# A change to a kernel

A Trainium2 kernel in Tile for eight cores. Each change is traced through the code before it is run; then its result is given, and at the end why.

## The inputs

From the reference program:

~~~python
D_MODEL = 2048
BATCH = 1
SEQ = 512
DEPTH = 1
CHUNK = 64
FOX_HEADS = 8
FOX_HEAD_DIM = 128
FOX_WIDTH = FOX_HEADS * FOX_HEAD_DIM
Q_BLOCK = 128
FORGET_BIAS_INIT = 3.0
POOL_WINDOWS = (2, 4, 8, 16)
POOL_GROUPS = len(POOL_WINDOWS)
POOL_WIDTH = 1024
POOL_GROUP_DIM = POOL_WIDTH // POOL_GROUPS
N_BRANCHES = 2
IN_SPLITS = (
    FOX_WIDTH,
    2 * FOX_WIDTH,
    3 * FOX_WIDTH,
    3 * FOX_WIDTH + FOX_HEADS,
    3 * FOX_WIDTH + FOX_HEADS + POOL_WIDTH,
)
IN_COLS = 3 * FOX_WIDTH + FOX_HEADS + POOL_WIDTH + N_BRANCHES * D_MODEL
PEER_HEADS = 8
PEER_KEYS = 128
PEER_EXPERTS = PEER_KEYS * PEER_KEYS
PEER_QUERY_DIM = 256
PEER_HALF = PEER_QUERY_DIM // 2
PEER_TOPK = 16
PEER_TOKEN_BLOCK = 128
RMS_EPS = 1e-6
kernel_name = "hybrid_fox_pool_peer_block"
_drawn_inputs = setup_float32
def setup_float32(seed: int = 0) -> dict:
    key = jax.random.key(0)
    ks = jax.random.split(key, 20)
    f32 = jnp.float32
    def nrm(k, shape, std):
        return jax.random.normal(k, shape, f32) * std
    return {
        "x": nrm(ks[0], (BATCH, SEQ, D_MODEL), 1.0),
        "norm1_g": 1.0 + nrm(ks[1], (DEPTH, D_MODEL), 0.02),
        "w_in": nrm(ks[2], (DEPTH, D_MODEL, IN_COLS), D_MODEL ** -0.5),
        "forget_bias": FORGET_BIAS_INIT + nrm(ks[3], (DEPTH, FOX_HEADS), 0.5),
        "q_norm_g": 1.0 + nrm(ks[4], (DEPTH, FOX_HEAD_DIM), 0.02),
        "k_norm_g": 1.0 + nrm(ks[5], (DEPTH, FOX_HEAD_DIM), 0.02),
        "pool_group_w": nrm(ks[6], (DEPTH, POOL_GROUPS, POOL_GROUP_DIM, POOL_GROUP_DIM),
                            POOL_GROUP_DIM ** -0.5),
        "pool_scale": 1.0 + nrm(ks[7], (DEPTH, POOL_WIDTH), 0.02),
        "w_branch_attn": nrm(ks[8], (DEPTH, FOX_WIDTH, D_MODEL), FOX_WIDTH ** -0.5),
        "w_branch_pool": nrm(ks[9], (DEPTH, POOL_WIDTH, D_MODEL), POOL_WIDTH ** -0.5),
        "w_out": nrm(ks[10], (DEPTH, D_MODEL, D_MODEL), D_MODEL ** -0.5),
        "norm2_g": 1.0 + nrm(ks[11], (DEPTH, D_MODEL), 0.02),
        "peer_w_query": nrm(ks[12], (DEPTH, D_MODEL, PEER_HEADS * PEER_QUERY_DIM), D_MODEL ** -0.5),
        "peer_sub_keys_1": nrm(ks[13], (DEPTH, PEER_HEADS, PEER_KEYS, PEER_HALF), PEER_HALF ** -0.5),
        "peer_sub_keys_2": nrm(ks[14], (DEPTH, PEER_HEADS, PEER_KEYS, PEER_HALF), PEER_HALF ** -0.5),
        "peer_expert_u": nrm(ks[15], (DEPTH, PEER_EXPERTS, D_MODEL), D_MODEL ** -0.5),
        "peer_expert_v": nrm(ks[16], (DEPTH, PEER_EXPERTS, D_MODEL), PEER_HEADS ** -0.5),
    }
def setup_float32(seed=0):
    import zlib
    import numpy as np
    out = dict(_drawn_inputs(seed))
    spreads = {}
    factors = {'norm1_g': 2.707,
     'q_norm_g': 6.212,
     'k_norm_g': 5.889,
     'pool_scale': 9.072,
     'norm2_g': 8.0}
    for name, (base, spread) in spreads.items():
        noise = np.random.default_rng([zlib.crc32(name.encode()), seed]).standard_normal(out[name].shape)
        drawn = base * np.exp(spread * noise) if base else spread * noise
        out[name] = __import__('jax').numpy.asarray(drawn.astype(out[name].dtype))
    for name, factor in factors.items():
        out[name] = (out[name] * factor).astype(out[name].dtype)
    return out
def setup_inputs():
    return {k: jnp.asarray(v).astype(jnp.bfloat16) for k, v in setup_float32(0).items()}
~~~

## The kernel

This version passes the check below. Parts that the changes do not touch are left out, as marked.

~~~python
import ml_dtypes
import numpy as np
import concourse.bass as bass
from concourse import mybir
BF = mybir.dt.bfloat16
F32 = mybir.dt.float32
I32 = mybir.dt.int32
U32 = mybir.dt.uint32
ACT = mybir.ActivationFunctionType
OP = mybir.AluOpType
AX = mybir.AxisListType.X
R8 = [list(range(8))]
C8 = ("core_a", "core_b", "hbm")
EPS = 1e-6
NT = 4
NV = 14
GPACE = 4
LPACE = 3
LAT = 0.2
WINDOWS = (2, 4, 8, 16)
PRIO = {
    "h": 1.0,
    "forget": 1.5,
    "chain": (1.09, 4.6, 4.7, 4.75),
    "x": 1.9,
    "e": 3.51,
    "mv": 7.652,
    "gather": 6.253,
    "prep": 3.99,
    "u": 4.5,
    "p": 3.81,
    "gates": 4.85,
    "a": (4.69, 8.1, 8.2, 8.3),
}
def input_shard_spec():
    return {
        "w_branch_attn": (None, None, C8),
        "w_branch_pool": (None, None, C8),
        "w_out": (None, None, C8),
        "peer_w_query": (None, None, C8),
        "peer_sub_keys_1": (None, C8, None, None),
        "peer_sub_keys_2": (None, C8, None, None),
        "peer_expert_u": (None, C8, None),
        "forget_bias": (None, C8),
    }
# ... lines 46 to 74 left out
class Sched:
    def __init__(self):
        self.free = {}
        self.ev = {}
        self.res = {}
        self.thr = []
        self.lastx = 0.0
        self.n = 0
    def add(self, prio, gen):
        self.n += 1
        t = {"p": prio, "n": self.n, "g": gen, "r": 0.0, "q": None}
        self.thr.append(t)
        self._next(t, None)
    def _next(self, t, val):
        while True:
            try:
                t["q"] = t["g"].send(val)
            except StopIteration:
                self.thr.remove(t)
                return
            val = None
            k = t["q"][0]
            if k == "set":
                self.ev[t["q"][1]] = t["r"]
            elif k == "rel":
                self.res[t["q"][1]].append((t["r"], t["q"][2] if len(t["q"]) > 2 else 0))
            elif k == "prio":
                t["p"] = t["q"][1]
            else:
                return
    def run(self):
        while self.thr:
            moved = False
            for t in sorted(self.thr, key=lambda t: t["p"]):
                k = t["q"][0]
                if k == "w" and t["q"][1] in self.ev:
                    t["r"] = max(t["r"], self.ev[t["q"][1]])
                    self._next(t, None)
                    moved = True
                    break
                if k == "acq" and self.res[t["q"][1]]:
                    pool = self.res[t["q"][1]]
                    tok = min(pool)
                    pool.remove(tok)
# ... lines 119 to 138 left out
            k, c = t["q"][0], t["q"][1]
            dma = self.free.get("DMA", 0.0)
            if k == "X":
                self.free[e] = st + 0.2
                end = max(dma, st + 0.6) + c
                self.free["DMA"] = end
                t["r"] = self.lastx = end + 0.8
            elif k == "G":
                self.free[e] = st + 0.97
                end = max(dma, st + 1.2) + c
                self.free["DMA"] = end
                self.ev[t["q"][2]] = end + 1.6
                t["r"] = st + 0.97
            elif k == "LD":
                self.free[e] = st + 0.1
                end = max(dma, st + 0.5) + c
                self.free["DMA"] = end
                self.ev[t["q"][2]] = end + 1.6
                t["r"] = st + 0.1
# ... lines 158 to 162 left out
def kernel(tc, ins, outs):
# ... lines 164 to 168 left out
    V = ins["peer_expert_v"][0]
    E = mybir.EngineType
    from contextlib import ExitStack
    es = ExitStack()
    with es:
        W = es.enter_context(tc.sbuf_pool(name="W", bufs=1))
        T = es.enter_context(tc.sbuf_pool(name="T", bufs=2))
        PS = es.enter_context(tc.psum_pool(name="PS", bufs=1))
        BIG = es.enter_context(tc.sbuf_pool(name="BIG", bufs=1))
        VB = es.enter_context(tc.sbuf_pool(name="VB", bufs=1))
        es.enter_context(tc.manual_schedule(engines={E.PE, E.DVE, E.Activation, E.Pool, E.SP}))
        sch = Sched()
        NB = {"g": 3, "t": 2, "a": 2, "po": 1}
        for k, n in NB.items():
            sch.res[k] = [(0.0, 0)] * n
        def ps(tag, shape, dt=F32, name=None):
            return PS.tile(shape, dt, tag=tag, name=name or tag, bufs=NB[tag])
        cb = W.tile([128, 2688], BF, name="cb")
        cf = W.tile([128, 552], F32, name="cf")
        d_cb = nc.inline_tensor(cb_np, name="cst_bf")
        d_cf = nc.inline_tensor(cf_np, name="cst_f")
        gr = W.tile([48, 128], BF, name="gr")
        wm = BIG.tile([128, 16, 512], BF, name="wm", offset=0)
        wgt = BIG.tile([128, 16, 2, 256], BF, name="wgt", offset=16384)
        hT = [BIG.tile([128, 16, 128], BF, name=f"hT{j}", offset=32768 + 4096 * j) for j in range(NT)]
        xts = [BIG.tile([128, 2048], BF, name=f"xt{j}", offset=49152 + 4096 * j) for j in range(NT)]
        wfl = W.tile([128, 16, 1], BF, name="wfl")
        fb = W.tile([128, 1], BF, name="fb")
        sk = W.tile([128, 2, 128], BF, name="sk")
        wgr = VB.tile([128, 8, 256], BF, name="wgr", offset=0)
        wbp = VB.tile([128, 8, 256], BF, name="wbp", offset=4096)
        xo = VB.tile([128, 4, 256], BF, name="xo", offset=8192)
        wgT = VB.tile([128, 8, 256], BF, name="wgT", offset=12288)
        wba = VB.tile([128, 8, 256], BF, name="wba", offset=32768)
        wp = VB.tile([128, 8, 256], BF, name="wp", offset=36864)
        wo = VB.tile([128, 16, 256], BF, name="wo", offset=40960)
        wq = VB.tile([128, 16, 256], BF, name="wq", offset=49152)
        xw = [W.tile([128, 16, 32], BF, name=f"xw{j}") for j in range(NT)]
        ones_bf = W.tile([128, 1], BF, name="ones_bf")
        ones_f = W.tile([1, 128], F32, name="ones_f")
        gT = W.tile([128, 44], F32, name="gT")
        xTo = W.tile([128, 4, 2, 128], BF, name="xTo")
        kyT = W.tile([128, 2, 128], BF, name="kyT")
        kT = W.tile([128, 512], BF, name="kT")
        vp = [W.tile([128, 256], BF, name=f"vp{j}") for j in range(NT)]
# ... lines 214 to 216 left out
        M = cb[:, 384:1920].rearrange("p (k g t) -> p k g t", k=3, g=4)
# ... lines 218 to 223 left out
        mhalf = W.tile([128, 1], F32, name="mhalf")
        warm = W.tile([128, 1], F32, name="warm")
        loads = []
        def paced(lst, i, pace):
            if i >= pace:
                tc.add_manual_dep(
                    lst[i].ins,
                    lst[i - pace].ins.name,
                    mybir.DependencyInfo(mybir.DependencyClass.Sync, mybir.DependencyReason.DATA),
                    reason="pace",
                )
# ... lines 235 to 243 left out
        def ld_wm(i):
            return (f"wm{i}", 3.1, wm[:, :, 128 * i : 128 * i + 128], w_in[:, :, bass.ds(1024 * i + pid * 128, 128)])
        def ld_pool(g):
            return (
                f"wm{3 + g}",
                0.9,
                wm[:, :, 384 + 32 * g : 416 + 32 * g],
                w_in[:, :, bass.ds(3080 + 256 * g + pid * 32, 32)],
            )
        def ld_gate(s):
            return (f"wgt{s}", 3.2, wgt[:, :, s, :], w_in[:, :, bass.ds(4104 + 2048 * s + pid * 256, 256)])
        LD = [("x0", 1.6, xts[0][:], ins["x"][0, 0:128, :]), ("cb", 0.4, cb[:, 0:384], d_cb[:, 0:384])]
# ... lines 256 to 272 left out
        def load(name, cost, o, i):
            if len(names) >= LPACE:
                yield "w", names[-LPACE]
            yield "LD", cost, name
            names.append(name)
            loads.append(nc.sync.dma_start(out=o, in_=i))
            paced(loads, len(loads) - 1, LPACE)
        def th_load():
            for one in LD:
                if one[0] == "U":
                    slot = yield "acq", "ur"
                    yield from load_u(one[1], slot)
                else:
                    yield from load(*one)
        def rsqrt(dst, src, n, w):
            a = T.tile([128, w], F32, name=f"rsa{w}")
            h = T.tile([128, w], F32, name=f"rsh{w}")
            b = T.tile([128, w], I32, name=f"rsb{w}")
            v = nc.vector
            v.tensor_scalar(out=a[:], in0=src, scalar1=1.0 / n, scalar2=EPS, op0=OP.mult, op1=OP.add)
            v.tensor_scalar(out=h[:], in0=src, scalar1=-0.5 / n, scalar2=-0.5 * EPS, op0=OP.mult, op1=OP.add)
            v.tensor_scalar(out=b[:], in0=a[:].bitcast(I32), scalar1=1, scalar2=None, op0=OP.logical_shift_right)
            v.tensor_scalar(
                out=dst.bitcast(I32), in0=b[:], scalar1=-1.0, scalar2=float(0x5F3759DF), op0=OP.mult, op1=OP.add
            )
            for _ in range(3):
                for i in range(w):
                    y, c = dst[:, i : i + 1], a[:, i : i + 1]
                    v.scalar_tensor_tensor(out=c, in0=y, scalar=h[:, i : i + 1], in1=y, op0=OP.mult, op1=OP.mult)
                for i in range(w):
                    y, c = dst[:, i : i + 1], a[:, i : i + 1]
                    v.scalar_tensor_tensor(out=y, in0=c, scalar=1.5, in1=y, op0=OP.add, op1=OP.mult)
        def exchange(dst, src, repeat=None, rearrange=None):
            with tc.collective(replica_groups=R8, shared_outs=[dst], sems=1) as cc:
                inc = cc.remote_dma_broadcast_einops(
                    dst, src, remote_sem=cc.sems[0], repeat=repeat, rearrange=rearrange
                )
                cc.wait_inc(cc.sems[0], inc, acquire=[dst])
        AG = "R p f -> S p R f"
        for r, n in (
            ("rv", 4), ("sq", 3), ("pay", 3), ("th", 3), ("qk", 2), ("ur", 2), ("hh", 4), ("at", 2), ("y", 2), ("o", 2), ("q", 1), ("e", 1), ("H", 2)
        ):
            sch.res[r] = [(0.0, i) for i in range(n)]
        sch.res["v"] = []
        def th_const():
            yield "POOL", 0.5
            nc.gpsimd.memset(mhalf[:], -0.5)
            nc.gpsimd.memset(ones_bf[:], 1.0)
            nc.gpsimd.memset(ones_f[:], 1.0)
            for j in range(NT):
                nc.gpsimd.memset(xw[j][:], 0.0)
            yield "ACT", 1.4
            nc.scalar.activation(warm[:], mhalf[:], ACT.Exp)
            yield "w", "cb"
            yield "acq", "t"
            yield "PE", 0.1
            gp = ps("t", [128, 42], BF, name="gp")
            nc.tensor.transpose(gp[:], gr[:42, :], ident[:42, :42])
            yield "DVE", 0.2
            nc.vector.tensor_copy(gT[:, 0:42], gp[:])
            nc.vector.scalar_tensor_tensor(
                out=gT[:, 42:43], in0=gT[:, 40:41], scalar=128.0 ** -0.5, in1=gT[:, 41:42], op0=OP.mult, op1=OP.mult
            )
            yield "rel", "t"
            yield "set", "const"
        def th_h(j):
            xt = xts[j]
            yield "w", f"x{j}"
            yield "acq", "hh"
            yield "acq", "sq"
            yield "ACT", 1.9
            junk = T.tile([128, 2048], BF, name="junk", tag="sq", bufs=3)
            ss = T.tile([128, 1], F32, name="ss", bufs=4)
            nc.scalar.activation(junk[:], xt[:], ACT.Square, accum_out=ss[:])
            yield "rel", "sq"
            yield "POOL", 0.7
            r1 = T.tile([128, 1], F32, name="r1", bufs=4)
            ra = T.tile([128, 1], F32, name="ra", bufs=4)
# ... lines 351 to 379 left out
        def th_forget():
# ... lines 381 to 393 left out
            xf = T.tile([128, 4], F32, name="xf", bufs=1)
# ... lines 395 to 397 left out
            ab = T.tile([128, 4], F32, name="ab", bufs=1)
# ... lines 399 to 402 left out
            sp = T.tile([128, 4], F32, name="sp", bufs=1)
# ... lines 404 to 496 left out
        th = {}
        def th_p(j):
            h = hT[j]
            yield "w", f"h{j}"
            yield "w", "wm0"
            yield "w", "wm1"
            yield "acq", "a"
            for d4 in range(0, 16, 8):
                yield "PE", 1.05
                if d4 == 0:
                    mps[j] = ps("a", [128, 256], name=f"stage_p_mp{j}")
                mp = mps[j]
                for dt in range(d4, d4 + 8):
                    nc.tensor.matmul(
                        mp[:], lhsT=h[:, dt, :], rhs=wm[:, dt, 0:256], start=(dt == 0), stop=(dt == 15)
                    )
            yield "set", f"pqk{j}"
            for i in range(2, 7):
                yield "w", f"wm{i}"
            yield "acq", "a"
            for d4 in range(0, 16, 8):
                yield "PE", 1.05
                if d4 == 0:
                    mv = ps("a", [128, 256], name=f"stage_p_mv{j}")
                for dt in range(d4, d4 + 8):
                    nc.tensor.matmul(
                        mv[:], lhsT=h[:, dt, :], rhs=wm[:, dt, 256:512], start=(dt == 0), stop=(dt == 15)
                    )
            yield "set", f"pm{j}"
            yield "ACT", 0.35
            nc.scalar.copy(vp[j][:], mv[:])
            yield "rel", "a"
            yield "set", f"vp{j}"
        def th_gates(j):
            h = hT[j]
            yield "w", f"h{j}"
            yield "w", "wgt0"
            if j:
                yield "w", f"gates{j - 1}"
            yield "acq", "g"
            for ct in range(4):
                yield "w", f"wgt{ct // 2}"
                yield "PE", 1.06
                if ct == 0:
                    gp_ = ps("g", [128, 4, 128], name=f"stage_gates{j}")
                for dt in range(16):
                    nc.tensor.matmul(
                        gp_[:, ct, :],
                        lhsT=wgt[:, dt, ct // 2, 128 * (ct % 2) : 128 * (ct % 2) + 128],
                        rhs=h[:, dt, :],
                        start=(dt == 0),
                        stop=(dt == 15),
                    )
            yield "acq", "th"
            yield "ACT", 0.5
            th[j] = T.tile([128, 512], BF, name="th", bufs=3)
            nc.scalar.activation(th[j][:], gp_[:].rearrange("p a b -> p (a b)"), ACT.Tanh, scale=0.5)
            yield "rel", "g"
            yield "set", f"gates{j}"
        x2T = {}
        cols = {}
        def th_chain(j):
            K = 128 * (j + 1)
# ... lines 560 to 563 left out
            s2 = T.tile([128, 2], F32, name="s2")
            jk = T.tile([128, 128], BF, name="jk", bufs=1)
# ... lines 566 to 568 left out
            rq = T.tile([128, 2], F32, name="rq")
            rsqrt(rq[:], s2[:], 128, 2)
            qk = T.tile([128, 2, 128], BF, name="qk")
# ... lines 572 to 584 left out
            qT = T.tile([128, 128], BF, name="qT", bufs=4)
# ... lines 586 to 601 left out
            nm = T.tile([128, 1], F32, name="nm")
            nc.vector.reduce_max(nm[:], sp[:, :K], axis=AX, negate=True)
            yield "ACT", 0.2 + 0.1 * (j + 1)
            p = T.tile([128, 512], BF, name="p")
            sm = T.tile([128, 1], F32, name="sm")
# ... lines 607 to 609 left out
            rs = T.tile([128, 1], F32, name="rs")
# ... lines 611 to 618 left out
            pT = T.tile([128, 4, 128], BF, name="pT")
# ... lines 620 to 639 left out
            for i in range(j + 1):
                nc.tensor.matmul(mx[:, 0, :], lhsT=vp[i][:, 0:128], rhs=pT[:, i, :], start=(i == 0), stop=(i == j))
            yield "acq", "pay"
            yield "ACT", 0.35
            pay = T.tile([128, 2, 128], BF, name="pay1", tag="pay", bufs=3)
            nc.scalar.copy(pay[:], mx[:])
            yield "rel", "g"
            yield "acq", "rv"
            yield "X", 1.5
            rv = T.tile([128, 8, 256], BF, name="rv1", tag="rv", bufs=4)
            exchange(rv[:], pay[:].rearrange("p a t -> p (a t)"), repeat=AG)
            yield "rel", "at"
            yield "rel", "pay"
            yield "w", "wba"
            yield "w", "prep_y"
# ... lines 655 to 657 left out
            for s in range(2):
# ... lines 659 to 661 left out
                for ct in range(2):
                    for r in range(8):
                        nc.tensor.matmul(
                            yp[:, 2 * s + ct, :],
                            lhsT=(wba, wp)[s][:, r, 128 * ct : 128 * ct + 128],
                            rhs=rv[:, r, 128 * s : 128 * s + 128],
                            start=(r == 0),
                            stop=(r == 7),
                        )
            yield "rel", "rv"
            yield "acq", "pay"
            yield "DVE", 0.9
            t1 = T.tile([128, 512], BF, name="t1", bufs=1)
            nc.vector.scalar_tensor_tensor(
                out=t1[:], in0=th[j][:], scalar=1.0, in1=yp[:].rearrange("p a b -> p (a b)"), op0=OP.add, op1=OP.mult
            )
            pay = T.tile([128, 256], BF, name="pay2", tag="pay", bufs=3)
            nc.vector.tensor_tensor(out=pay[:], in0=t1[:, 0:256], in1=t1[:, 256:512], op=OP.add)
            yield "rel", "th"
            yield "rel", "g"
            if j == NT - 1:
                yield "rel", "v", 8
                yield "rel", "v", 9
            yield "acq", "rv"
            yield "X", 1.5
            rv2 = T.tile([128, 8, 256], BF, name="rv2", tag="rv", bufs=4)
            exchange(rv2[:], pay[:], repeat=AG)
            yield "rel", "y"
            yield "rel", "pay"
            yield "w", "wo"
            yield "w", "prep_o"
            yield "acq", "o"
            yield "acq", "g"
            for ct in range(2):
# ... lines 696 to 698 left out
                for dt in range(16):
                    nc.tensor.matmul(
                        xp[:, ct, :],
                        lhsT=wo[:, dt, 128 * ct : 128 * ct + 128],
                        rhs=rv2[:, dt // 2, 128 * (dt % 2) : 128 * (dt % 2) + 128],
                        start=(dt == 0),
                        stop=(dt == 15),
                    )
            yield "rel", "rv"
            yield "acq", "pay"
            yield "DVE", 0.4
            pay = T.tile([128, 256], BF, name="pay3", tag="pay", bufs=3)
# ... lines 711 to 718 left out
            yield "rel", "g"
            if j == NT - 1:
                yield "rel", "v", 10
                yield "rel", "v", 11
            yield "X", 1.5
            x2 = T.tile([128, 8, 256], BF, name="x2T", bufs=4)
            exchange(x2[:], pay[:], repeat=AG)
            yield "rel", "o"
            yield "rel", "pay"
            x2 = x2[:].rearrange("p r (c t) -> p (r c) t", c=2)
            x2T[j] = x2
            yield "set", f"x2{j}"
            yield "w", "prep_q"
            yield "acq", "q"
            yield "acq", "g"
            for hf in range(2):
# ... lines 735 to 749 left out
            qb = T.tile([128, 2, 128], BF, name="qb")
# ... lines 751 to 759 left out
            s = T.tile([128, 2, 128], F32, name="s", tag="tk", bufs=2)
            nc.scalar.copy(s[:], sps[:])
            yield "rel", "g"
            v = T.tile([128, 2, 16], F32, name="v")
            iu = T.tile([128, 2, 16], U32, name="iu")
            for hf in range(2):
                yield "DVE", 0.65
                if hf == 0:
                    s_ = T.tile([128, 2, 128], F32, name="s_", tag="tk", bufs=2)
# ... lines 769 to 777 left out
            fi = T.tile([128, 2, 16], F32, name="fi")
            nc.vector.tensor_copy(fi[:], iu[:])
            cand = T.tile([128, 16, 16], F32, name="cand", tag="tk", bufs=2)
# ... lines 781 to 788 left out
            ts = T.tile([128, 16], F32, name="ts")
            pu = T.tile([128, 16], U32, name="pu")
            cand2 = T.tile([128, 256], F32, name="cand2", tag="tk", bufs=2)
# ... lines 792 to 798 left out
            k12 = T.tile([128, 2, 16], U32, name="k12")
# ... lines 800 to 803 left out
            kf = T.tile([128, 2, 16], F32, name="kf")
            nc.vector.tensor_copy(kf[:], k12[:])
            eq = T.tile([128, 32, 16], BF, name="eq", tag="tk", bufs=2)
# ... lines 807 to 817 left out
            pay = T.tile([128, 4, 16], F32, name="payi")
# ... lines 819 to 822 left out
            nb = T.tile([128, 1], F32, name="nb")
# ... lines 824 to 827 left out
            ex = T.tile([128, 16], F32, name="ex")
            sm = T.tile([128, 1], F32, name="sm2")
            nc.scalar.activation(ex[:], ts[:], ACT.Exp, bias=nb[:], scale=rstd[:], accum_out=sm[:])
            yield "DVE", 0.3
            rs = T.tile([128, 1], F32, name="rs2")
# ... lines 833 to 836 left out
            rows = T.tile([16, 4, 8, 16], F32, name="rows", bufs=1)
# ... lines 838 to 844 left out
            c = T.tile([128, 4, 16], F32, name="cols", bufs=4)
            nc.vector.tensor_copy(c[:], tq[:])
            ei = T.tile([128, 16], I32, name="ei", bufs=4)
# ... lines 848 to 850 left out
            i2r = T.tile([16, 128], BF, name="i2r", bufs=4)
# ... lines 852 to 857 left out
        def th_norm2(j):
            yield "w", f"qb{j}"
            x2 = x2T[j]
            yield "acq", "sq"
            yield "ACT", 1.9
            sq = T.tile([128, 16, 128], BF, name="sq", tag="sq", bufs=3)
            nc.scalar.activation(sq[:], x2, ACT.Square)
            yield "acq", "g"
            yield "PE", 1.1
            ssp = ps("g", [128, 1], name=f"stage_q_ssp{j}")
            for dt in range(16):
                nc.tensor.matmul(ssp[:], lhsT=sq[:, dt, :], rhs=ones_bf[:], start=(dt == 0), stop=(dt == 15))
            yield "rel", "sq"
            yield "DVE", 2.0
            rstd = T.tile([128, 1], F32, name="rstd", bufs=4)
            rsqrt(rstd[:], ssp[:], 2048, 1)
            rstds[j] = rstd
            yield "rel", "g"
            yield "set", f"rstd{j}"
            yield "DVE", 0.3
            nc.vector.tensor_copy(xw[j][:, :, 16 * (j % 2) : 16 * (j % 2) + 16], x2[:, :, bass.ds(pid * 16, 16)])
            yield "set", f"xw{j}"
        vt = {}
        gath = []
        def th_gather():
            for n in range(16 * NT):
                j, t = n // 16, n % 16
                yield "w", f"idx{j}"
                if n >= GPACE:
                    yield "w", f"v{n - GPACE}"
                slot = yield "acq", "v"
                yield "G", 1.6, f"v{n}"
                v = VB.tile([128, 2048], BF, name=f"v{n}", offset=4096 * slot)
                gath.append(
                    nc.gpsimd.indirect_dma_start(
                        out=v[:],
# ... lines 894 to 900 left out
        U_OFF = [49152, 57344, 0, 8192, 32768, 40960, 16384, 24576]
        uT = {}
        ur = {}
        def load_u(ch, slot):
# ... lines 905 to 908 left out
            ur[ch] = (VB.tile([128, 16, 256], BF, name=f"ur{ch}", offset=16384 + 8192 * slot), slot)
# ... lines 910 to 916 left out
        def th_u():
            n = 0
            for ch in range(8):
# ... lines 920 to 931 left out
                for k in range(2):
                    dt = 2 * ch + k
                    for hf in range(2):
                        sch.add(U_PRIO, u_piece(ch, k, hf))
                        yield "w", f"up{ch}{k}{hf}"
        U_PRIO = PRIO["u"]
        def u_piece(ch, k, hf):
            dt = 2 * ch + k
            yield "acq", "a"
            yield "PE", 0.55
            yield "set", f"up{ch}{k}{hf}"
            if uT[ch] is None:
                uT[ch] = BIG.tile([128, 2, 2048], BF, name=f"uT{ch}", offset=U_OFF[ch])
            tp = ps("a", [128, 8, 128], BF, name=f"stage_u_tp{ch}")
            for i in range(8):
                nc.tensor.transpose(tp[:, i, :], ur[ch][0][:, 8 * hf + i, 128 * k : 128 * k + 128], ident)
            dst = uT[ch][:, k, 1024 * hf : 1024 * hf + 1024]
            src = tp[:].rearrange("p a b -> p (a b)")
            sc = gT[:, 16 + dt : 17 + dt]
            if hf == 0:
                yield "DVE", 1.15
                nc.vector.tensor_scalar(out=dst, in0=src, scalar1=sc, scalar2=None, op0=OP.mult)
            else:
                yield "ACT", 0.95
                nc.scalar.activation(dst, src, ACT.Copy, scale=sc)
            yield "rel", "a"
            if k == 1 and hf == 1:
                yield "rel", "ur", ur[ch][1]
                if ch >= 6:
                    yield "rel", "v", 4 + 2 * ur[ch][1]
                    yield "rel", "v", 5 + 2 * ur[ch][1]
                if ch == 7:
                    yield "set", "U"
        arv = {}
        def th_a(j):
            yield "w", "U"
            yield "w", f"x2{j}"
            if j:
                yield "w", f"adone{j - 1}"
            x2 = x2T[j]
            yield "acq", "sq"
            asnd = T.tile([128, 8, 16, 16], BF, name="asnd", tag="sq", bufs=3)
            for gq in range(4):
                yield "acq", "a"
                for i in range(4):
                    yield "PE", 1.06
                    if i == 0:
                        ap_ = ps("a", [128, 4, 128], name=f"stage_a{j}")
                    e0 = 128 * (4 * gq + i)
                    for dt in range(16):
                        nc.tensor.matmul(
                            ap_[:, i, :], lhsT=uT[dt // 2][:, dt % 2, e0 : e0 + 128], rhs=x2[:, dt, :],
                            start=(dt == 0), stop=(dt == 15),
                        )
                sch.add(PRIO["x"], a_evac(j, gq, ap_, asnd))
                if gq == 3:
                    yield "set", f"adone{j}"
        def a_evac(j, gq, ap_, asnd):
            sch.thr[-1]["r"] = sch.free["PE"] + LAT
            yield "ACT", 0.6
            nc.scalar.copy(
                asnd[:, :, 4 * gq : 4 * gq + 4, :].rearrange("p s i t -> p i s t"),
                ap_[:].rearrange("p i (s t) -> p i s t", s=8),
            )
            yield "rel", "a"
            if gq == 3:
                yield "acq", "rv"
                yield "X", 1.5
                ar = T.tile([128, 8, 256], BF, name="ar", tag="rv", bufs=4)
                exchange(ar[:], asnd[:].rearrange("p s i t -> p s (i t)"), rearrange="R p S f -> S p R f")
                yield "rel", "sq"
                arv[j] = ar
                yield "set", f"ar{j}"
        Hs = {}
        p2s = {}
        def th_p2(j):
            yield "w", f"idx{j}"
            i2r = cols[j][2]
            if j:
                yield "w", f"H{j - 1}"
            yield "acq", "sq"
            for tq in range(4):
                yield "acq", "g"
                yield "PE", 0.35
                bp = ps("g", [128, 4, 128], name=f"stage_e_bp{j}")
                for k in range(4):
                    nc.tensor.matmul(
                        bp[:, k, :], lhsT=ident[:16, 4 * tq + k : 4 * tq + k + 1].to_broadcast([16, 128]), rhs=i2r[:],
                        start=True, stop=True,
                    )
                yield "DVE", 0.65
                if tq == 0:
                    p2s[j] = T.tile([128, 16, 128], BF, name="p2", tag="sq", bufs=3)
                nc.vector.tensor_scalar(
                    out=p2s[j][:, 4 * tq : 4 * tq + 4, :], in0=bp[:], scalar1=iota_p, scalar2=None, op0=OP.is_equal
                )
                yield "rel", "g"
            yield "set", f"p2{j}"
        def th_e(j):
            yield "w", f"ar{j}"
            yield "w", f"p2{j}"
            c, ei, i2r = cols[j]
            p2 = p2s[j]
            ar = arv[j][:].rearrange("p r (i t) -> p (r i) t", t=16)
            yield "acq", "e"
            asel = T.tile([128, 16], F32, name="asel")
            for tq in range(4):
                sch.add(PRIO["e"], e_piece(j, tq, asel, p2, ar, c))
            for tq in range(4):
                yield "w", f"H{j}{tq}"
            yield "rel", "sq"
            yield "rel", "rv"
            yield "rel", "e"
            yield "set", f"H{j}"
        def e_piece(j, tq, asel, p2, ar, c):
            yield "acq", "g"
            yield "PE", 0.35
            ep = ps("g", [128, 4, 128], name=f"stage_e_ep{j}")
            for k in range(4):
                nc.tensor.matmul(ep[:, k, :], lhsT=p2[:, 4 * tq + k, :], rhs=ar[:, :, 4 * tq + k], start=True, stop=True)
            yield "DVE", 2.4
            q = slice(4 * tq, 4 * tq + 4)
            for k in range(4):
                t = 4 * tq + k
                jk = T.tile([128, 128], BF, name="jk2", bufs=1)
                nc.vector.scalar_tensor_tensor(
                    out=jk[:], in0=iota128, scalar=c[:, 0, t : t + 1], in1=ep[:, k, :],
                    op0=OP.is_equal, op1=OP.mult, accum_out=asel[:, t : t + 1],
                )
            a = T.tile([128, 4], F32, name="ga")
            nc.vector.tensor_tensor(out=a[:], in0=asel[:, q], in1=c[:, 3, q], op=OP.mult)
            u = T.tile([128, 4], F32, name="gu")
            nc.vector.tensor_tensor(out=u[:], in0=a[:], in1=a[:], op=OP.mult)
            nc.vector.tensor_scalar(out=u[:], in0=u[:], scalar1=0.044715, scalar2=1.0, op0=OP.mult, op1=OP.add)
            nc.vector.tensor_tensor(out=u[:], in0=u[:], in1=a[:], op=OP.mult)
            yield "rel", "g"
            yield "ACT", 0.25
            nc.scalar.activation(u[:], u[:], ACT.Tanh, scale=0.7978845608028654)
            if tq == 0:
                yield "acq", "H"
            else:
                yield "w", f"H{j}{tq - 1}"
            yield "DVE", 0.6
            nc.vector.scalar_tensor_tensor(out=u[:], in0=u[:], scalar=1.0, in1=a[:], op0=OP.add, op1=OP.mult)
            nc.vector.scalar_tensor_tensor(
                out=u[:], in0=u[:], scalar=0.5, in1=c[:, 2, q], op0=OP.mult, op1=OP.mult
            )
            if tq == 0:
                Hs[j] = T.tile([128, 16, 32], BF, name="H")
            o16 = 16 - 16 * (j % 2)
            nc.vector.tensor_tensor(
                out=Hs[j][:, q, :], in0=sel48[:, q, o16 : o16 + 32], in1=u[:].unsqueeze(2).to_broadcast([128, 4, 32]),
                op=OP.mult,
            )
            yield "set", f"H{j}{tq}"
# ... lines 1087 to 1117 left out
        def out_part(j, po):
            sch.thr[-1]["r"] = sch.free["PE"] + LAT
            yield "ACT", 0.5
            ob = T.tile([128, 512], BF, name="ob", tag="t1", bufs=1)
            nc.scalar.copy(ob[:], po[:])
            yield "rel", "po"
            yield "acq", "rv"
            yield "acq", "rv"
            yield "X", 3.0
            o_ = [T.tile([128, 8, 256], BF, name="orv", tag="rv", bufs=4) for _ in range(2)]
            with tc.collective(replica_groups=R8, shared_outs=[o_[0][:], o_[1][:]], sems=2) as cc:
                inc = [
                    cc.remote_dma_broadcast_einops(
                        o_[hf][:], ob[:, 256 * hf : 256 * hf + 256], remote_sem=cc.sems[hf], repeat=AG
                    )
                    for hf in range(2)
                ]
                for hf in range(2):
                    cc.wait_inc(cc.sems[hf], inc[hf], acquire=[o_[hf][:]])
            for hf in range(2):
                for cq in range(4):
                    for pr in range(2):
# ... lines 1140 to 1143 left out
                        c0 = 512 * cq + 256 * hf
                        (nc.sync if pr else nc.scalar).dma_start(
                            out=out[t0 : t0 + 128, c0 : c0 + 256].rearrange("(r i) f -> i r f", i=16),
                            in_=o_[hf][p0 : p0 + 16, :, :],
                        )
                yield "rel", "rv"
        sch.add(0, th_load())
        sch.add(0, th_const())
        for j in range(NT):
            sch.add(PRIO["h"] + 0.1 * j, th_h(j))
            sch.add(PRIO["p"] + 0.01 * j, th_p(j))
            sch.add(PRIO["gates"] + 0.01 * j, th_gates(j))
            sch.add(PRIO["chain"][j], th_chain(j))
            sch.add(PRIO["chain"][j] + 0.05, th_norm2(j))
            sch.add(PRIO["a"][j], th_a(j))
            sch.add(PRIO["e"] + 0.1 * j, th_e(j))
            sch.add(PRIO["e"] + 0.15 + 0.01 * j, th_p2(j))
        sch.add(PRIO["forget"], th_forget())
        sch.add(PRIO["prep"], th_prep_y())
        sch.add(PRIO["prep"] + 0.1, th_prep_o())
# ... lines 1164 to 1169 left out
~~~

## The check

Each version is built for the chip and then run in the instruction-level simulator with its race detector on. The run must end, and the outputs must be finite and agree with the reference within bounds. A version can fail by a data race, a semaphore race, a deadlock, NaN or inf, wrong values, a read of memory that it has not written, or a refusal by the build. The simulator fills memory that was never written with NaN and refuses most reads of bytes that still belong to an earlier tile. Tile gives a tile its slot at its first write; tiles of one tag take their slots in the order in which the code first writes them, while other ready work may be reordered; a deadlock over slots is found when the kernel is built.

## Change 1, to the kernel above

~~~diff
--- before.py
+++ after.py
@@ -13,7 +13,8 @@
 C8 = ("core_a", "core_b", "hbm")
 EPS = 1e-6
 NT = 4
-NV = 14
+NSLOT = 25
+RESERVE = 4
 GPACE = 4
 LPACE = 3
 LAT = 0.2
@@ -21,16 +22,17 @@
 PRIO = {
     "h": 1.0,
     "forget": 1.5,
-    "chain": (1.09, 4.6, 4.7, 4.75),
+    "chain": (2.0, 4.6, 4.7, 4.75),
+    "query": (2.05, 4.65, 4.72, 4.77),
     "x": 1.9,
-    "e": 3.51,
-    "mv": 7.652,
-    "gather": 6.253,
-    "prep": 3.99,
+    "e": 3.0,
+    "mv": 3.5,
+    "gather": 3.8,
+    "prep": 4.0,
     "u": 4.5,
-    "p": 3.81,
+    "p": 4.8,
     "gates": 4.85,
-    "a": (4.69, 8.1, 8.2, 8.3),
+    "a": (8.0, 8.1, 8.2, 8.3),
 }
 def input_shard_spec():
     return {
@@ -112,7 +114,7 @@
                     self._next(t, None)
                     moved = True
                     break
-                if k == "acq" and self.res[t["q"][1]]:
+                if k == "acq" and len(self.res[t["q"][1]]) > (t["q"][2]() if len(t["q"]) > 2 else 0):
                     pool = self.res[t["q"][1]]
                     tok = min(pool)
                     pool.remove(tok)
@@ -142,12 +144,13 @@
                 self.free[e] = st + 0.2
                 end = max(dma, st + 0.6) + c
                 self.free["DMA"] = end
-                t["r"] = self.lastx = end + 0.8
+                self.lastx = end + 0.8
+                t["r"] = end + 2.8
             elif k == "G":
                 self.free[e] = st + 0.97
                 end = max(dma, st + 1.2) + c
                 self.free["DMA"] = end
-                self.ev[t["q"][2]] = end + 1.6
+                self.ev[t["q"][2]] = end + 2.4
                 t["r"] = st + 0.97
             elif k == "LD":
                 self.free[e] = st + 0.1
@@ -310,10 +313,13 @@
                 cc.wait_inc(cc.sems[0], inc, acquire=[dst])
         AG = "R p f -> S p R f"
         for r, n in (
-            ("rv", 4), ("sq", 3), ("pay", 3), ("th", 3), ("qk", 2), ("ur", 2), ("hh", 4), ("at", 2), ("y", 2), ("o", 2), ("q", 1), ("e", 1), ("H", 2)
+            ("pay", 3), ("th", 3), ("qk", 2), ("ur", 2), ("hh", 4), ("at", 2), ("y", 2), ("o", 2), ("q", 1), ("e", 1), ("H", 2)
         ):
             sch.res[r] = [(0.0, i) for i in range(n)]
-        sch.res["v"] = []
+        sch.res["v"] = [(0.0, i) for i in range(14, NSLOT)]
+        def buf(slot, shape, name):
+            return VB.tile(shape, BF, name=name, offset=4096 * slot)
+        x2_open = [NT]
         def th_const():
             yield "POOL", 0.5
             nc.gpsimd.memset(mhalf[:], -0.5)
@@ -339,12 +345,12 @@
             xt = xts[j]
             yield "w", f"x{j}"
             yield "acq", "hh"
-            yield "acq", "sq"
+            slot = yield "acq", "v"
             yield "ACT", 1.9
-            junk = T.tile([128, 2048], BF, name="junk", tag="sq", bufs=3)
+            junk = buf(slot, [128, 2048], f"junk{j}")
             ss = T.tile([128, 1], F32, name="ss", bufs=4)
             nc.scalar.activation(junk[:], xt[:], ACT.Square, accum_out=ss[:])
-            yield "rel", "sq"
+            yield "rel", "v", slot
             yield "POOL", 0.7
             r1 = T.tile([128, 1], F32, name="r1", bufs=4)
             ra = T.tile([128, 1], F32, name="ra", bufs=4)
@@ -644,9 +650,9 @@
             pay = T.tile([128, 2, 128], BF, name="pay1", tag="pay", bufs=3)
             nc.scalar.copy(pay[:], mx[:])
             yield "rel", "g"
-            yield "acq", "rv"
+            slot = yield "acq", "v"
             yield "X", 1.5
-            rv = T.tile([128, 8, 256], BF, name="rv1", tag="rv", bufs=4)
+            rv = buf(slot, [128, 8, 256], f"rvp{j}")
             exchange(rv[:], pay[:].rearrange("p a t -> p (a t)"), repeat=AG)
             yield "rel", "at"
             yield "rel", "pay"
@@ -668,7 +674,7 @@
                             start=(r == 0),
                             stop=(r == 7),
                         )
-            yield "rel", "rv"
+            yield "rel", "v", slot
             yield "acq", "pay"
             yield "DVE", 0.9
             t1 = T.tile([128, 512], BF, name="t1", bufs=1)
@@ -682,9 +688,9 @@
             if j == NT - 1:
                 yield "rel", "v", 8
                 yield "rel", "v", 9
-            yield "acq", "rv"
+            slot = yield "acq", "v"
             yield "X", 1.5
-            rv2 = T.tile([128, 8, 256], BF, name="rv2", tag="rv", bufs=4)
+            rv2 = buf(slot, [128, 8, 256], f"rvq{j}")
             exchange(rv2[:], pay[:], repeat=AG)
             yield "rel", "y"
             yield "rel", "pay"
@@ -704,7 +710,7 @@
                         start=(dt == 0),
                         stop=(dt == 15),
                     )
-            yield "rel", "rv"
+            yield "rel", "v", slot
             yield "acq", "pay"
             yield "DVE", 0.4
             pay = T.tile([128, 256], BF, name="pay3", tag="pay", bufs=3)
@@ -720,14 +726,24 @@
             if j == NT - 1:
                 yield "rel", "v", 10
                 yield "rel", "v", 11
+            x2slot[j] = yield "acq", "v"
+            x2_open[0] -= 1
             yield "X", 1.5
-            x2 = T.tile([128, 8, 256], BF, name="x2T", bufs=4)
+            x2 = buf(x2slot[j], [128, 8, 256], f"xx{j}")
             exchange(x2[:], pay[:], repeat=AG)
             yield "rel", "o"
             yield "rel", "pay"
             x2 = x2[:].rearrange("p r (c t) -> p (r c) t", c=2)
             x2T[j] = x2
             yield "set", f"x2{j}"
+        x2slot = {}
+        def th_x2free(j):
+            for k in ("qb", "xw", "adone"):
+                yield "w", f"{k}{j}"
+            yield "rel", "v", x2slot[j]
+        def th_query(j):
+            yield "w", f"x2{j}"
+            x2 = x2T[j]
             yield "w", "prep_q"
             yield "acq", "q"
             yield "acq", "g"
@@ -858,16 +874,16 @@
         def th_norm2(j):
             yield "w", f"qb{j}"
             x2 = x2T[j]
-            yield "acq", "sq"
+            slot = yield "acq", "v"
             yield "ACT", 1.9
-            sq = T.tile([128, 16, 128], BF, name="sq", tag="sq", bufs=3)
+            sq = buf(slot, [128, 16, 128], f"sq{j}")
             nc.scalar.activation(sq[:], x2, ACT.Square)
             yield "acq", "g"
             yield "PE", 1.1
             ssp = ps("g", [128, 1], name=f"stage_q_ssp{j}")
             for dt in range(16):
                 nc.tensor.matmul(ssp[:], lhsT=sq[:, dt, :], rhs=ones_bf[:], start=(dt == 0), stop=(dt == 15))
-            yield "rel", "sq"
+            yield "rel", "v", slot
             yield "DVE", 2.0
             rstd = T.tile([128, 1], F32, name="rstd", bufs=4)
             rsqrt(rstd[:], ssp[:], 2048, 1)
@@ -885,7 +901,7 @@
                 yield "w", f"idx{j}"
                 if n >= GPACE:
                     yield "w", f"v{n - GPACE}"
-                slot = yield "acq", "v"
+                slot = yield "acq", "v", lambda: x2_open[0] + RESERVE
                 yield "G", 1.6, f"v{n}"
                 v = VB.tile([128, 2048], BF, name=f"v{n}", offset=4096 * slot)
                 gath.append(
@@ -935,6 +951,7 @@
                         sch.add(U_PRIO, u_piece(ch, k, hf))
                         yield "w", f"up{ch}{k}{hf}"
         U_PRIO = PRIO["u"]
+        u_left = [4] * 8
         def u_piece(ch, k, hf):
             dt = 2 * ch + k
             yield "acq", "a"
@@ -948,29 +965,32 @@
             dst = uT[ch][:, k, 1024 * hf : 1024 * hf + 1024]
             src = tp[:].rearrange("p a b -> p (a b)")
             sc = gT[:, 16 + dt : 17 + dt]
-            if hf == 0:
+            if sch.free["DVE"] < sch.free["ACT"]:
                 yield "DVE", 1.15
                 nc.vector.tensor_scalar(out=dst, in0=src, scalar1=sc, scalar2=None, op0=OP.mult)
             else:
                 yield "ACT", 0.95
                 nc.scalar.activation(dst, src, ACT.Copy, scale=sc)
             yield "rel", "a"
-            if k == 1 and hf == 1:
+            u_left[ch] -= 1
+            if u_left[ch] == 0:
                 yield "rel", "ur", ur[ch][1]
                 if ch >= 6:
                     yield "rel", "v", 4 + 2 * ur[ch][1]
                     yield "rel", "v", 5 + 2 * ur[ch][1]
-                if ch == 7:
+                if not any(u_left):
                     yield "set", "U"
         arv = {}
+        arslot = {}
+        p2slot = {}
         def th_a(j):
             yield "w", "U"
             yield "w", f"x2{j}"
             if j:
                 yield "w", f"adone{j - 1}"
             x2 = x2T[j]
-            yield "acq", "sq"
-            asnd = T.tile([128, 8, 16, 16], BF, name="asnd", tag="sq", bufs=3)
+            slot = yield "acq", "v"
+            asnd = buf(slot, [128, 8, 16, 16], f"asnd{j}")
             for gq in range(4):
                 yield "acq", "a"
                 for i in range(4):
@@ -983,10 +1003,10 @@
                             ap_[:, i, :], lhsT=uT[dt // 2][:, dt % 2, e0 : e0 + 128], rhs=x2[:, dt, :],
                             start=(dt == 0), stop=(dt == 15),
                         )
-                sch.add(PRIO["x"], a_evac(j, gq, ap_, asnd))
+                sch.add(PRIO["x"], a_evac(j, gq, ap_, asnd, slot))
                 if gq == 3:
                     yield "set", f"adone{j}"
-        def a_evac(j, gq, ap_, asnd):
+        def a_evac(j, gq, ap_, asnd, slot):
             sch.thr[-1]["r"] = sch.free["PE"] + LAT
             yield "ACT", 0.6
             nc.scalar.copy(
@@ -995,11 +1015,11 @@
             )
             yield "rel", "a"
             if gq == 3:
-                yield "acq", "rv"
+                arslot[j] = yield "acq", "v"
                 yield "X", 1.5
-                ar = T.tile([128, 8, 256], BF, name="ar", tag="rv", bufs=4)
+                ar = buf(arslot[j], [128, 8, 256], f"ar{j}")
                 exchange(ar[:], asnd[:].rearrange("p s i t -> p s (i t)"), rearrange="R p S f -> S p R f")
-                yield "rel", "sq"
+                yield "rel", "v", slot
                 arv[j] = ar
                 yield "set", f"ar{j}"
         Hs = {}
@@ -1009,7 +1029,7 @@
             i2r = cols[j][2]
             if j:
                 yield "w", f"H{j - 1}"
-            yield "acq", "sq"
+            p2slot[j] = yield "acq", "v"
             for tq in range(4):
                 yield "acq", "g"
                 yield "PE", 0.35
@@ -1021,7 +1041,7 @@
                     )
                 yield "DVE", 0.65
                 if tq == 0:
-                    p2s[j] = T.tile([128, 16, 128], BF, name="p2", tag="sq", bufs=3)
+                    p2s[j] = buf(p2slot[j], [128, 16, 128], f"p2{j}")
                 nc.vector.tensor_scalar(
                     out=p2s[j][:, 4 * tq : 4 * tq + 4, :], in0=bp[:], scalar1=iota_p, scalar2=None, op0=OP.is_equal
                 )
@@ -1039,8 +1059,8 @@
                 sch.add(PRIO["e"], e_piece(j, tq, asel, p2, ar, c))
             for tq in range(4):
                 yield "w", f"H{j}{tq}"
-            yield "rel", "sq"
-            yield "rel", "rv"
+            yield "rel", "v", p2slot[j]
+            yield "rel", "v", arslot[j]
             yield "rel", "e"
             yield "set", f"H{j}"
         def e_piece(j, tq, asel, p2, ar, c):
@@ -1058,9 +1078,9 @@
                     out=jk[:], in0=iota128, scalar=c[:, 0, t : t + 1], in1=ep[:, k, :],
                     op0=OP.is_equal, op1=OP.mult, accum_out=asel[:, t : t + 1],
                 )
-            a = T.tile([128, 4], F32, name="ga")
+            a = T.tile([128, 4], F32, name="ga", bufs=4)
             nc.vector.tensor_tensor(out=a[:], in0=asel[:, q], in1=c[:, 3, q], op=OP.mult)
-            u = T.tile([128, 4], F32, name="gu")
+            u = T.tile([128, 4], F32, name="gu", bufs=4)
             nc.vector.tensor_tensor(out=u[:], in0=a[:], in1=a[:], op=OP.mult)
             nc.vector.tensor_scalar(out=u[:], in0=u[:], scalar1=0.044715, scalar2=1.0, op0=OP.mult, op1=OP.add)
             nc.vector.tensor_tensor(out=u[:], in0=u[:], in1=a[:], op=OP.mult)
@@ -1121,10 +1141,12 @@
             ob = T.tile([128, 512], BF, name="ob", tag="t1", bufs=1)
             nc.scalar.copy(ob[:], po[:])
             yield "rel", "po"
-            yield "acq", "rv"
-            yield "acq", "rv"
+            oslot = []
+            for _ in range(2):
+                one = yield "acq", "v"
+                oslot.append(one)
             yield "X", 3.0
-            o_ = [T.tile([128, 8, 256], BF, name="orv", tag="rv", bufs=4) for _ in range(2)]
+            o_ = [buf(oslot[hf], [128, 8, 256], f"orv{j}{hf}") for hf in range(2)]
             with tc.collective(replica_groups=R8, shared_outs=[o_[0][:], o_[1][:]], sems=2) as cc:
                 inc = [
                     cc.remote_dma_broadcast_einops(
@@ -1146,7 +1168,7 @@
                             out=out[t0 : t0 + 128, c0 : c0 + 256].rearrange("(r i) f -> i r f", i=16),
                             in_=o_[hf][p0 : p0 + 16, :, :],
                         )
-                yield "rel", "rv"
+                yield "rel", "v", oslot[hf]
         sch.add(0, th_load())
         sch.add(0, th_const())
         for j in range(NT):
@@ -1154,7 +1176,9 @@
             sch.add(PRIO["p"] + 0.01 * j, th_p(j))
             sch.add(PRIO["gates"] + 0.01 * j, th_gates(j))
             sch.add(PRIO["chain"][j], th_chain(j))
-            sch.add(PRIO["chain"][j] + 0.05, th_norm2(j))
+            sch.add(PRIO["query"][j], th_query(j))
+            sch.add(PRIO["query"][j] + 0.005, th_norm2(j))
+            sch.add(0, th_x2free(j))
             sch.add(PRIO["a"][j], th_a(j))
             sch.add(PRIO["e"] + 0.1 * j, th_e(j))
             sch.add(PRIO["e"] + 0.15 + 0.01 * j, th_p2(j))
~~~

### Trace

1. The hunks, in order.
- Constants: `NV = 14` becomes `NSLOT = 25` and `RESERVE = 4`. `PRIO` is reordered and gains "query".
- `Sched.run`: `acq` may carry a callable threshold.
- Cost model: "X" sets `t["r"] = end + 2.8`; "G" uses 2.4.
- Resources: "rv" and "sq" vanish; "v" starts with ids 14..24; `buf()` makes VB tiles at 4096*slot; `x2_open = [NT]`.
- `junk`, `rvp`, `rvq`, `xx`, `sq`, `asnd`, `ar`, `p2` and `orv` move from T tags to VB slots.
- `th_chain` is cut after `x2{j}`; the rest is `th_query`. `th_x2free` is new.
- `th_gather` acquires with threshold `x2_open[0] + RESERVE`.
- `u_piece` picks DVE or ACT at run time and counts with `u_left`.
- `ga` and `gu` get bufs=4. The thread list gains query and x2free.

2. Slot map of VB. Slots 0 to 3 are `wgr` (0), `wbp` (4096), `xo` (8192), `wgT` (12288). `ur` uses 16384 + 8192*slot, so slots 4,5 and 6,7. `wba` 32768 is slot 8, `wp` 36864 slot 9, `wo` 40960 slots 10,11, `wq` 49152 slots 12,13, ending at 57344. New ids 14 to 24 cover bytes 57344 to 102399. They overlap no weight, and ids below 14 enter "v" only by explicit releases such as `yield "rel", "v", 8`. The releases of 0 to 3, 12 and 13 are in left-out lines. Each moved tile is 2048 BF elements, 4096 bytes: exactly one slot.

3. Space. VB grows by 11*4096 = 45056 bytes. T loses rv 4*4096 = 16384, sq 3*4096 = 12288, x2T 4*4096 = 16384: also 45056. `ga` and `gu` add two buffers each of 16 bytes, 32 padded, so 128 bytes. Net growth is 128 bytes per partition.

4. Scheduler syntax. `t["q"][2]() if len(t["q"]) > 2 else 0`: a plain acquire needs len > 0, as before. The gather yields a three-item tuple with a zero-argument lambda. `tok = min(pool)` returns the earliest token, and `slot = yield` receives its id in the same manner as `slot = yield "acq", "ur"`. `x2slot` is bound before any thread starts, since `sch.add` calls follow. `th_query` sets its own `x2 = x2T[j]`, and the visible later names (`s`, `v`, `iu`, `fi`, `pay`, `rs`) are created inside it.

5. Is any slot released before its last reader is emitted? One by one:
- `junk{j}`: written once by the Square, never read; released after.
- `rvp{j}`: matmuls for s = 0,1, ct, r are emitted, then `yield "rel", "v", slot`. `rvq{j}`: 2*16 matmuls, then the release. For `rvp{j}` the next statement to overwrite `slot` comes later, and for `rvq{j}` none follows, so the right id is returned.
- `sq{j}`: 16 matmuls against `ones_bf`, then release.
- `asnd{j}`: read only by the exchange, released after it. The four copies sit in separate `a_evac` threads on ACT; with two "a" banks, gq=2 and gq=3 can both be pending, and equal priority with an earlier `r` favours gq=2, whose matmuls end first.
- `p2{j}`, `ar{j}`: the four `e_piece` threads emit their PE reads before `H{j}{tq}` is set, and `th_e` waits for all four before releasing.
- `orv{j}{hf}`: eight output DMAs per half, then `oslot[hf]`.

6. x2 deserves its own check, because earlier it had four buffers and was never recycled. Visible readers: `nc.scalar.activation(sq[:], x2, ...)`, the `xw` copy, and `th_a`; the query matmuls are left out. `th_x2free` waits for "qb", "xw", "adone". `xw{j}` is set after the copy is emitted, `adone{j}` after gq=3's last matmul, and norm2 itself comes after `qb{j}`. The `qb` tile is made at 750 after the `hf` loop; the line that sets its event is left out. All visible readers precede the release.

7. What protects the bytes at reuse? The new tile at the same offset is a fresh VB tile, whose first write is ordered after the old tile's accessors, as the `v{n}` tiles over `wgr` or `ur` already require. For remote writes, `exchange` names `shared_outs=[dst]` and the reader side has `acquire=[dst]`. Every core runs one program, so `buf(slot, ...)` resolves to the same address on all eight.

8. Can the slot pool starve? A chain frees rvp before acquiring rvq, and frees that before acquiring x2, so it never holds one transient slot while seeking another. norm2 holds `sq` and then needs only "g". `th_a` holds asnd while seeking ar. First trip: x2(0) plus asnd0, then `adone0` returns x2(0) through x2free, then ar0. Worst middle trip: gathers stop at `len > x2_open[0] + 4`. After the last x2 they leave 4 free; p2(0), asnd0 and ar0 use 3, and x2(0) comes back. If a(1) to a(3) run ahead, each turns an x2 into an asnd and then an ar, with at most a passing extra slot. p2(j) waits for `H{j-1}`, so p2 does not pile up. `out_part` takes two slots one at a time, but other holders (e, mv) release without needing its output slots.

9. Gathers themselves: early on, with x2_open = 3, more than 7 free slots are needed. Of 11 initial slots plus released weight slots, some clear that line; later 25 slots minus held ones do. v slots return as `th_mv` consumes them; those lines are left out.

10. Can engine order deadlock? Manual order equals emission order. Since every release follows the emission of all readers, a first write in a slot depends only on instructions emitted earlier. Symmetric programs keep that true across cores.

11. `e_piece` tiles: a `gu` is last read in the DVE group after "w H{j}{tq-1}". Four pieces may open before the first closes; bufs=4 holds exactly four, and "e" with one token keeps j+1 out until all four are done.

12. `u_piece`: the engine test reads `sch.free["DVE"]` and `["ACT"]`, both set long before by `th_const` and `th_h`. Both branches read the bf16 PSUM tile and write bf16 in SBUF. The Trainium skill's PSUM page lets VectorE and ScalarE read any dtype there. With evacuations now able to finish out of order, does U fire early? `if not any(u_left)` needs all 32 pieces, so every uT write is emitted before `th_a` reads. `u_left[ch] == 0` means all four transposes of `ur[ch]` are emitted before slots 4 to 7 go back.

13. Would ch 6 and 7 share one `ur` slot? ch 7 takes the token freed by ch 5, which closes ahead of ch 6 with two "a" banks and equal priorities; slots 4,5 and 6,7 are then returned once each.

14. Cross-thread tags: "tk", `v` and `iu` live only in `th_query`, which acquires the single "q" token. `t1` is shared with `ob` in order, each consumed by the next emitted instructions. PRIO shifts p behind u; the guards of uT over hT and wm are in `th_u`, left out.

15. Weighing. No definite fault was found. The riskiest new access is the remote write of an exchange into a recycled VB slot, above all one that held x2; it is closed by `th_x2free`'s three waits and `shared_outs=[dst]`. Residual risk is slot starvation, the 128 bytes and left-out uses of removed names. The forecast is a pass.

Verdict before the run: it passes the check (chance of passing: 70 in 100).

### Result

The version passed the check.

## Why change 1 passed

A near version deadlocked:

~~~text
concourse.bass_interp.DeadlockException: Deadlock detected!
Tile ga_2624 (needed by I-2625, InstTensorTensor from kernel.py::1063) is waiting for a slot of tag 'ga' (without tag= or offset=, a tile's tag is its name) of pool 'T' (bufs=2); all of that tag's slots are held by ga_2501, ga_2560.
Tile v12_2707 (needed by I-2710, InstDMACopy from kernel.py::893) is waiting for a slot of tag 'offset=16384 bytes=4096 bufs=1 align_bytes=32' of pool 'VB' (bufs=1); all of that tag's slots are held by v4_2014.
If the tiles on a line above must be live at the same time, raise bufs= for their tag or give some of them another tag.
[cut]
~~~

From that version to this one (the hunks that bear on the fault; 26 others are left out):

~~~diff
--- before.py
+++ after.py
@@ -1060,7 +1079,7 @@
                     op0=OP.is_equal, op1=OP.mult, accum_out=asel[:, t : t + 1],
                 )
-            a = T.tile([128, 4], F32, name="ga")
+            a = T.tile([128, 4], F32, name="ga", bufs=4)
             nc.vector.tensor_tensor(out=a[:], in0=asel[:, q], in1=c[:, 3, q], op=OP.mult)
-            u = T.tile([128, 4], F32, name="gu")
+            u = T.tile([128, 4], F32, name="gu", bufs=4)
             nc.vector.tensor_tensor(out=u[:], in0=a[:], in1=a[:], op=OP.mult)
             nc.vector.tensor_scalar(out=u[:], in0=u[:], scalar1=0.044715, scalar2=1.0, op0=OP.mult, op1=OP.add)
~~~

The place the message names is `e_piece`, the only printed code that makes `ga`. It writes `ga` and `gu`, yields for a Tanh, then stops at `yield "acq", "H"` (tq 0) or `yield "w", f"H{j}{tq - 1}"` before its last DVE reads of both. `th_e` adds four such pieces at once, so pieces 1 to 3 can write before piece 0 has read.

With pool T's default of two buffers, a third write needs a slot whose last reader is emitted later under the manual schedule. The near run's message shows this: `ga_2624` waits while `ga_2501` and `ga_2560` hold both slots. That these are three pieces of one j is likely, since "e" has one token. The `v12_2707` wait on `v4_2014` is likely a follower.

Here `name="ga", bufs=4` and `name="gu", bufs=4` cover all four. `th_e` releases "e" only after the four events `H{j}{tq}`, each set after that piece's last reads, so a fifth cannot open. The rule comes from the code and the message.

The printed hunk does not show what else the near version holds: 26 hunks are left out, so the change that put the third piece early cannot be read here, and the pass does not test the two `bufs=4` edits alone. No printed line bounded `ga` to its two buffers in the first kernel either, which passed; its emission order likely never opened a third piece early. No run of the new priorities alone is shown.

On a chip. No chip run of this version is shown, and a pass in the simulator leaves that open.

The trace in hindsight. Step 11 decided it: four pieces, four buffers, one "e" token. It names `gu`; the last group reads `ga` too, as `in1=a[:]`.

Step 14 is false for `ob`: "each consumed by the next emitted instructions". After the copy come `yield "rel", "po"`, two acquires of "v" and `yield "X", 3.0`, so other threads can emit in between.

Step 1 is false where it says that `u_piece` picks DVE or ACT "at run time": `if sch.free["DVE"] < sch.free["ACT"]` is Python in the scheduler, settled while the kernel is built. Step 12's "all four transposes" are four pieces of eight transposes each; its conclusion stands.

The slot sums hold: 11 × 4096 = 45056, equal to 16384 + 12288 + 16384; `ga` and `gu` add 4 × 32 = 128.

Steps 8 and 9 leaned on the left-out `th_mv`, steps 5 and 13 on a partly printed selection rule, step 14 also on `th_u`. The pass settles starvation and space for this schedule. Step 15 placed the greatest risk in recycled x2 slots; the near run shows `ga`.

To carry over. When a change to priorities or cost constants reorders a manual schedule, count for each tagged tile how many coroutines can write it before the first one's last read is emitted. Compare that count with the tag's buffers, and find the token that caps it.
